# A change to a kernel

A Trainium2 kernel in raw Bass. Each change is traced through the code before it is run; then its result is given, and at the end why.

## The inputs

From the reference program:

~~~python
D_MODEL = 1024
BATCH = 1
SEQ = 2048
DEPTH = 2
CHUNK = 64
MEM_LEN = 256
HEAD_DIM = 64
EPS = 1e-6
A_HEADS = 8
A_KV_HEADS = 2
A_WINDOW = 128
A_WIN_CHUNKS = A_WINDOW // CHUNK
B_HEADS = 8
SB_BLOCK = 128
C_HEADS = 16
C_KV_LATENT = 256
IDX_HEADS = 8
IDX_DIM = 64
C_TOPK_MAX = 256
C_BLOCK = 128
M_HEADS = 4
A_W = A_HEADS * HEAD_DIM
A_KVW = A_KV_HEADS * HEAD_DIM
B_W = B_HEADS * HEAD_DIM
C_W = C_HEADS * HEAD_DIM
M_W = M_HEADS * HEAD_DIM
EVEN_SPLITS = (A_W, A_KVW, A_KVW, A_W, B_W, B_W, B_W, B_W, M_W, M_W)
EVEN_IN = sum(EVEN_SPLITS)
EVEN_OUT = A_W + B_W + M_W
ODD_SPLITS = (C_W, C_KV_LATENT, IDX_HEADS * IDX_DIM, IDX_DIM, IDX_HEADS, C_W, M_W, M_W)
ODD_IN = sum(ODD_SPLITS)
ODD_OUT = C_W + M_W
N_EVEN = (DEPTH + 1) // 2
N_ODD = DEPTH // 2
kernel_name = 'hybrid_swa_stickbreak_dsa_memory_trunk'
_drawn_inputs = setup_inputs
def setup_inputs(seed: int = 0) -> dict:
    key = jax.random.key(seed)
    ks = jax.random.split(key, 20)
    def nrm(k, shape, scale):
        return jax.random.normal(k, shape, jnp.float32) * scale
    return {
        'x': nrm(ks[0], (BATCH, SEQ, D_MODEL), 1.0),
        'mem': nrm(ks[1], (BATCH, MEM_LEN, D_MODEL), 1.0),
        'e_norm': 1.0 + nrm(ks[2], (N_EVEN, D_MODEL), 0.02),
        'e_w_in': nrm(ks[3], (N_EVEN, D_MODEL, EVEN_IN), D_MODEL ** -0.5),
        'e_sinks': nrm(ks[4], (N_EVEN, A_HEADS), 0.5),
        'e_mem_norm': 1.0 + nrm(ks[5], (N_EVEN, D_MODEL), 0.02),
        'e_w_mem_kv': nrm(ks[6], (N_EVEN, D_MODEL, 2 * M_W), D_MODEL ** -0.5),
        'e_w_out': nrm(ks[7], (N_EVEN, EVEN_OUT, D_MODEL), EVEN_OUT ** -0.5),
        'o_norm': 1.0 + nrm(ks[8], (N_ODD, D_MODEL), 0.02),
        'o_w_in': nrm(ks[9], (N_ODD, D_MODEL, ODD_IN), D_MODEL ** -0.5),
        'o_kv_norm': 1.0 + nrm(ks[10], (N_ODD, C_KV_LATENT), 0.02),
        'o_w_uk': nrm(ks[11], (N_ODD, C_KV_LATENT, C_HEADS, HEAD_DIM), C_KV_LATENT ** -0.5),
        'o_w_uv': nrm(ks[12], (N_ODD, C_KV_LATENT, C_HEADS, HEAD_DIM), C_KV_LATENT ** -0.5),
        'o_mem_norm': 1.0 + nrm(ks[13], (N_ODD, D_MODEL), 0.02),
        'o_w_mem_kv': nrm(ks[14], (N_ODD, D_MODEL, 2 * M_W), D_MODEL ** -0.5),
        'o_w_out': nrm(ks[15], (N_ODD, ODD_OUT, D_MODEL), ODD_OUT ** -0.5),
        'final_norm': 1.0 + nrm(ks[16], (D_MODEL,), 0.02),
    }
def setup_inputs(seed=0):
    import zlib
    import numpy as np
    out = dict(_drawn_inputs(seed))
    spreads = {}
    factors = {'e_sinks': 3.945,
     'e_mem_norm': 5.96,
     'o_kv_norm': 8.0,
     'o_mem_norm': 8.0,
     'final_norm': 2.862}
    for name, (base, spread) in spreads.items():
        noise = np.random.default_rng([zlib.crc32(name.encode()), seed]).standard_normal(out[name].shape)
        drawn = base * np.exp(spread * noise) if base else spread * noise
        out[name] = __import__('jax').numpy.asarray(drawn.astype(out[name].dtype))
    for name, factor in factors.items():
        out[name] = (out[name] * factor).astype(out[name].dtype)
    return out
~~~

## The kernel

This version passes the check below. Parts that the changes do not touch are left out, as marked.

~~~python
from contextlib import ExitStack
import concourse.bass as bass
from concourse import mybir
F32 = mybir.dt.float32
BF16 = mybir.dt.bfloat16
F32R = mybir.dt.float32r
I32 = mybir.dt.int32
U32 = mybir.dt.uint32
U8 = mybir.dt.uint8
ALU = mybir.AluOpType
ACT = mybir.ActivationFunctionType
AX_X = mybir.AxisListType.X
P = 128
S = 2048
D = 1024
NT = S // P
HD = 64
EPS = 1e-6
MEM = 256
TOPK = 256
LAT = 256
A_HEADS, B_HEADS, C_HEADS, I_HEADS, M_HEADS = 8, 8, 16, 8, 4
SCALE = HD ** -0.5
# ... lines 24 to 27 left out
BANK = 512
# ... lines 29 to 31 left out
GB = BANK // P
# ... lines 33 to 40 left out
class Scope:
# ... lines 42 to 50 left out
    def __exit__(self, *e):
        if self.taken and e[0] is None:
            with self.nc.Block() as block:
                @block.sync
                def _(sp):
                    numbers = sorted(s.num for s in self.taken)
                    first = numbers[0]
                    for n, after in zip(numbers, numbers[1:] + [None]):
                        if after != n + 1:
                            sp.sem_clear(range(first, n + 1))
                            first = after
# ... lines 62 to 64 left out
    def sb(self, name, shape, dt=F32, side=None):
        return self.ctx.enter_context(self.nc.sbuf_tensor(self.tag + name, shape, dt, side=side))
    def ps(self, name, shape, dt=F32):
        return self.ctx.enter_context(self.nc.psum_tensor(self.tag + name, shape, dt))
    def sem(self, name):
        self.taken.append(self.ctx.enter_context(self.nc.semaphore(self.tag + name)))
        return self.taken[-1]
# ... lines 72 to 91 left out
def make_constants(nc, sc, e_sinks):
# ... lines 93 to 104 left out
    with Scope(nc) as st:
# ... lines 106 to 109 left out
        with nc.Block() as block:
# ... lines 111 to 130 left out
            def _(dve):
                v = nc.vector
                dve.wait_ge(ordered, 1)
                first, second = c.not_after
                for n in range(2):
                    v.tensor_copy(second[n * HD:(n + 1) * HD, :], first[HD:P, :]).then_inc(ordered, 1)
# ... lines 137 to 169 left out
def project(nc, srcT, KT, T, w_fm, nfm, fm_scale, fm_out, tm_jobs, WW=2 * P, beside=None, fetch=(), fetched_from=0, ahead=None):
# ... lines 171 to 180 left out
    with Scope(nc) as sc:
# ... lines 182 to 186 left out
        scale = sc.sb("scale", [P, 2])
# ... lines 188 to 206 left out
        with nc.Block() as block:
# ... lines 208 to 315 left out
            def _(act):
# ... lines 317 to 324 left out
                def step(i, k):
                    nc.scalar.copy(scale[:, k:k + 1], fm_scale[:, bass.ds(i * 2 + k, 1)]).then_inc(scale_set, 1)
# ... lines 327 to 366 left out
def project_halves(nc, hT, late_dram, w_fm, nfm, fm_scale, fm_out, jobs_of, beside, between, ramp):
    KT, WW, TG = D // P, 2 * P, 2
# ... lines 369 to 394 left out
    with Scope(nc) as sc:
# ... lines 396 to 420 left out
        with nc.Block() as block:
# ... lines 422 to 501 left out
            def _(act):
# ... lines 503 to 508 left out
                for e, (u, x) in enumerate(events()):
                    half, n, of_rows = unit(u)
                    if not of_rows:
# ... lines 512 to 514 left out
                        scale = fm_scale[:, n:n + 1]
                        nc.scalar.mul(parts[b][:, 0, :], acc[e % 4][:], scale)
                        nc.scalar.mul(parts[b][:, 1, :].bitcast(F32), acc[e % 4][:], scale).then_inc(raw_made, 1)
# ... lines 518 to 549 left out
def latent_products(nc, c, ckv, gain, w_keys, w_values, kc, vc, search, keys):
    KT, CH, NP, NF, NV = LAT // P, 4, NT // 2, 8, 4
# ... lines 552 to 554 left out
    with Scope(nc) as sc:
# ... lines 556 to 569 left out
        g_in = sc.sem("g_in")
# ... lines 571 to 606 left out
        with nc.Block() as block:
            @block.sync
            def _(sp):
# ... lines 610 to 630 left out
                sp.dma_start(g[:], gain.broadcast_to([P, LAT])).then_inc(g_in, 16)
# ... lines 632 to 654 left out
            def _(act):
# ... lines 656 to 666 left out
                def weights_hi(q):
                    act.wait_ge(w_in[q], 16)
                    nc.scalar.copy(wh[:, piece(q)], raw[:, piece(q)]).then_inc(w_hi, 1)
# ... lines 670 to 673 left out
                def columns(e, k):
# ... lines 675 to 679 left out
                    nc.scalar.copy(parts[f % NR][:, 1, :].bitcast(F32), acc[e % 4][:]).then_inc(raw_made, 1)
                    act.wait_ge(raw_made, f + 1)
                    act.sem_inc(emptied, 1)
                def value_rows(e, k, t):
# ... lines 684 to 687 left out
                    nc.scalar.copy(rows[r % 4][:, t % TG, :], acc[e % 4][:, 0:LAT]).then_inc(emptied, 1)
# ... lines 689 to 728 left out
            def _(dve):
                def mean(q):
                    dve.wait_ge(squared, 2 * q + 2)
                    nc.vector.tensor_scalar(rms[:, 2 * q:2 * q + 2], ss[:, 2 * q:2 * q + 2], 1.0 / LAT, EPS,
                                            ALU.mult, ALU.add).then_inc(mean_made, 1)
                def normalize(q):
# ... lines 735 to 737 left out
                    if q == 0:
                        dve.wait_ge(g_in, 16)
                    for t in range(2 * q, 2 * q + 2):
                        nc.vector.scalar_tensor_tensor(out=cx[:, t, :], in0=cx[:, t, :], scalar=rstd[:, t:t + 1],
                                                       in1=g[:], op0=ALU.mult, op1=ALU.mult).then_inc(normed, 1)
# ... lines 743 to 787 left out
            def _(pe):
                def turn(t):
                    pe.wait_ge(normed, t + 1)
                    if t >= 4:
                        pe.wait_ge(taken, t - 3)
                    for j in range(KT):
                        last = nc.tensor.transpose(tp[t % 4][:, j * P:(j + 1) * P], cx[:, t, j * P:(j + 1) * P],
                                                   c.ident[:])
                    last.then_inc(turned, 1)
# ... lines 797 to 826 left out
def first_norms(nc, c, x, mem, gains, w_keys, w_values, km, vm, hT):
    KT, MT, NX, R, TPB, MH = D // P, MEM // P, NT, 8, 3, MEM
# ... lines 829 to 831 left out
    with Scope(nc) as sc:
# ... lines 833 to 844 left out
        g_in = sc.sems("g_in", 3)
# ... lines 846 to 879 left out
        with nc.Block() as block:
            @block.sync
            def _(sp):
                def rows(q):
                    src = mem if q < 2 else x[(q - 2) * 2 * P:(q - 1) * 2 * P, :]
                    if q >= R // 2:
                        sp.wait_ge(turned, 2 * (q - R // 2) + 2)
                    if q:
                        sp.dma_start(xs[q % (R // 2)][:], src.rearrange("(t p) d -> p t d", p=P)).then_inc(x_in[q], 16)
# ... lines 889 to 903 left out
                sp.dma_start(g[0][:], gains[0].broadcast_to([P, D])).then_inc(g_in[0], 16)
                rows(1)
                sp.dma_start(g[1][:], gains[1].broadcast_to([P, D])).then_inc(g_in[1], 16)
                weights(0)
                rows(2)
                sp.dma_start(g[2][:], gains[2].broadcast_to([P, D])).then_inc(g_in[2], 16)
# ... lines 910 to 939 left out
            def _(act):
# ... lines 941 to 964 left out
                def evacuate(e):
# ... lines 966 to 968 left out
                    if of_keys(e):
                        nc.scalar.copy(parts[e % 4][:, 0, :], acc[e % 2][:, 0:MH])
                        nc.scalar.copy(parts[e % 4][:, 1, :].bitcast(F32), acc[e % 2][:, 0:MH]).then_inc(emptied, 1)
                    else:
                        nc.scalar.copy(parts[e % 4][:, 0, :].bitcast(F32), acc[e % 2][:, 0:MH]).then_inc(emptied, 1)
                    if e >= 1:
                        store(e - 1)
                def hi_part(i):
# ... lines 977 to 979 left out
                    nc.scalar.copy(turned_parts(i)[0], in_bank(i)).then_inc(hi_made, 1)
# ... lines 981 to 998 left out
            def _(dve):
                def mean(q):
                    dve.wait_ge(squared, 2 * q + 2)
                    nc.vector.tensor_scalar(rms[:, 2 * q:2 * q + 2], ss[:, 2 * q:2 * q + 2], 1.0 / D, EPS,
                                            ALU.mult, ALU.add).then_inc(mean_made, 1)
# ... lines 1004 to 1012 left out
                for q in range(NP):
# ... lines 1014 to 1016 left out
                    if q < 3:
                        dve.wait_ge(g_in[q], 16)
# ... lines 1019 to 1028 left out
            def _(pe):
                def turn(i):
                    pe.wait_ge(normed, i + 1)
                    if i >= TPB:
                        pe.wait_ge(evacuated, i - TPB + 1)
                    for j in range(KT):
                        last = nc.tensor.transpose(tp[i % TPB][:, j * P:(j + 1) * P], tile(i)[:, j * P:(j + 1) * P],
                                                   c.ident[:])
                    last.then_inc(turned, 1)
# ... lines 1038 to 1074 left out
        self.j, self.hh, self.b, self.kbs = j, hh, b, kbs
class Group:
    def __init__(self, ui, u, a, m, first, last):
        self.ui, self.u, self.a, self.m, self.first, self.last = ui, u, a, m, first, last
# ... lines 1079 to 1093 left out
TURNS = [[0, 1], [2, 3], *([b] for b in range(NT - 1, 7, -1)), [7, 6], [5, 4]]
BLOCKS = [b for turn in TURNS for b in turn]
def paired_groups(pairs):
    units, out = [], []
    for j in range(pairs):
        for turn, x, b in ((n, x, b) for n, turn in enumerate(TURNS) for x, b in enumerate(turn)):
# ... lines 1100 to 1111 left out
        u.turn_end = done_at[u.turn]
    return units, out
class PairTiles:
    def __init__(self, nc, sc, q_rows, k_rows, vals, gates, side=None, ones=0):
# ... lines 1116 to 1121 left out
        self.g_in = sc.sem("g_in")
# ... lines 1123 to 1138 left out
    def load_values(self, sp, v, p, arrived):
# ... lines 1140 to 1142 left out
        for hh in range(2):
            x0 = hh * self.width
            sp.dma_start(v[:, :, x0:x0 + HD], token_view(self.vals, p * P + hh * HD, HD)).then_inc(arrived, 16)
    def load(self, sp):
        self.load_part(sp, 0, 0)
        self.load_values(sp, self.v, 0, self.v_in)
        sp.dma_start(self.g[:], token_view(self.gates, 0, P)).then_inc(self.g_in, 16)
        for part in (3, 2, 1):
            self.load_part(sp, 0, part)
    def score(self, nc, gs, banks, stop=True):
        for n, (q, k) in enumerate(((0, 2), (1, 2), (0, 3))):
            for g, bank in zip(gs, banks):
                u, half = g.u, slice(g.u.hh * HD, (g.u.hh + 1) * HD)
                query = self.tile(q, u.j, u.b // GB)[half, u.b % GB * P:(u.b % GB + 1) * P]
                last = nc.tensor.matmul(bank[:, 0:g.m * P], query, self.tile(k, u.j, g.a // GB)[half, 0:g.m * P],
                                        start=(n == 0), stop=(n == 2 and stop))
        return last
# ... lines 1160 to 1170 left out
def feed_group(nc, o_ps, pT, v, g, vc, fed, w=HD):
    for x in range(g.m):
        for half in range(2):
            x0 = (g.u.hh * g.m + x) * HD
            last = nc.tensor.matmul(o_ps[half * HD:(half + 1) * HD, 0:w], pT[half][:, x0:x0 + HD],
                                    v[:, g.u.kbs[g.a + x], vc:vc + w],
                                    start=(g.first and x == 0 and g.u.hh == 0), stop=(g.last and x == g.m - 1),
                                    skip_group_check=True)
    last.then_inc(fed, 1)
def sparse_attention(nc, c, fm, kc, vc, gc, y, scores, ahead, tiles):
    slope = slopes(C_HEADS)
    PAIRS, SW = C_HEADS // 2, ahead.width
    units, gs = paired_groups(PAIRS)
    NG, LEAD, EXP_LEAD, R, US, BATCH, TB = len(gs), 16, 6, 16, 32, 4, 8
# ... lines 1185 to 1187 left out
    turns = [[u for u in units if u.turn == n] for n in range(units[-1].turn + 1)]
    ends = [turn[0].turn_end // BATCH for turn in turns]
    freed_at = {part: 1 + max(u.end for u in units[:2 * NT] if u.b == part * GB) for part in (1, 2, 3)}
    made_by = [sum(map(len, turns[:n + 1])) for n in range(len(turns))]
    with Scope(nc) as sc:
        ahead.spare(sc)
        v = [ahead.v, sc.sb("v1", [P, NT, 2 * SW])]
        gt = [ahead.g, sc.sb("g1", [P, NT, 2 * HD])]
        probs = [sc.sb(f"probs{k}", [P, BANK]) for k in range(R)]
        pT = [sc.sb(f"pT{k}", [P, BANK]) for k in range(TB)]
# ... lines 1198 to 1202 left out
        ob = [sc.sb(f"ob{k}", [P, 4 * HD]) for k in range(2)]
# ... lines 1204 to 1206 left out
        o_ps = [sc.ps(f"o{k}", [P, BANK]) for k in range(2)]
        v_in = [ahead.v_in, sc.sem("v_in1")]
        g_in = [ahead.g_in, sc.sem("g_in1")]
# ... lines 1210 to 1219 left out
        fed = sc.sem("fed")
        slopes_set = sc.sem("slopes_set")
        tables_set = sc.sem("tables_set")
        drained = sc.sem("drained")
        out_made = sc.sem("out_made")
        with nc.Block() as block:
            @block.sync
            def _(sp):
                def load_values(p):
                    if p >= 2:
                        sp.wait_ge(fed, (p - 1) * PER_PAIR)
# ... lines 1231 to 1233 left out
                    sp.dma_start(gt[p % 2][:], token_view(gc, p * P, P)).then_inc(g_in[p % 2], 16)
                for p in range(PAIRS):
# ... lines 1236 to 1243 left out
                    if p + 1 < PAIRS:
                        sp.wait_ge(out_made, (p + 1) * 2 * NT)
                        sp.dma_start(token_view(y, p * P, P), gt[p % 2][:]).then_inc(y_stored[p % 2], 16)
                tiles.load_weights(sp)
                p = PAIRS - 1
                for r in range(4):
                    own = slice(-r % 4 * GB, (-r % 4 + 1) * GB)
                    sp.wait_ge(out_made, 2 * p * NT + (r + 1) * 2 * GB)
# ... lines 1252 to 1260 left out
            def _(pe):
                seen = set()
                def score(k):
                    pair = gs[k:k + 2]
                    u = pair[0].u
                    for part in (u.b // GB, pair[0].a // GB):
                        if (u.j, part) not in seen:
                            ahead.wait_part(pe, u.j, part)
                            seen.add((u.j, part))
                    if k >= 4:
                        pe.wait_ge(biased, k - 2)
                    ahead.score(nc, pair, [s_ps[x % 4] for x in (k, k + 1)]).then_inc(scored, 2)
                def turn(n):
                    pe.wait_ge(exp_made, n + 2)
                    for x in range(max(0, n - 2), n):
                        pe.wait_ge(taken[who[x]], nth[x])
                    turn_pair(nc, c, t_ps, [probs[x % R] for x in (n, n + 1)], gs[n:n + 2], turned)
                def feed(n):
                    g = gs[n]
                    u, p = g.u, g.u.j
                    if g.first and u.turn >= 2:
                        pe.wait_ge(drained, u.turn - 1)
# ... lines 1283 to 1289 left out
                    x0 = u.slot * SW
                    feed_group(nc, o_ps[u.turn % 2][:, x0:x0 + SW], [pT[(n - u.hh + x) % TB] for x in range(2)],
                               v[p % 2], g, SW * u.hh, fed, SW)
                for k in range(0, LEAD, 2):
                    score(k)
                for n in range(0, NG, BATCH):
                    turn(n)
                    if n + LEAD < NG:
                        score(n + LEAD)
                        score(n + LEAD + 2)
                    turn(n + 2)
                    if n:
                        for x in range(n - BATCH, n):
                            feed(x)
                for x in range(NG - BATCH, NG):
                    feed(x)
            def copy_out(eng, copy, n):
                if n >= TB:
                    eng.wait_ge(fed, n // 2 * 2 - TB + 2)
                eng.wait_ge(turned, n // 2 * 2 + 2)
                copy(pT[n % TB][:, 0:gs[n].m * P], t_ps[n % 2][:, 0:gs[n].m * P]).then_inc(taken[who[n]], 1)
            @block.scalar
            def _(act):
                def exponential(k):
                    if k >= NG:
                        return
                    g = gs[k]
                    u, us = g.u, g.ui % US
                    if g.first:
                        act.wait_ge(max_made, g.ui // 2 + 1)
                    e = probs[k % R][:, 0:g.m * P]
                    nc.scalar.activation(e, e, ACT.Exp, bias=nmx[:, us:us + 1], scale=slope[2 * u.j + u.hh]
# ... lines 1322 to 1324 left out
                for n in range(0, NG, BATCH):
                    copy_out(act, nc.scalar.copy, n)
                    exponential(n + EXP_LEAD)
                    exponential(n + EXP_LEAD + 1)
                    copy_out(act, nc.scalar.copy, n + 2)
                    copy_out(act, nc.scalar.copy, n + 3)
# ... lines 1331 to 1333 left out
            def _(pool):
# ... lines 1335 to 1337 left out
                for n, turn in enumerate(turns):
                    p, b, w = turn[0].j, min(u.b for u in turn), len(turn) // 2
                    if n % len(TURNS) == 0:
                        pool.wait_ge(g_in[p % 2], (p // 2 + 1) * 16)
                    pool.wait_ge(drained, n + 1)
                    own = gt[p % 2][:, b:b + w, :]
                    nc.gpsimd.tensor_tensor(own, ob[n % 2][:, 0:w * P].rearrange("p (b d) -> p b d", b=w), own,
                                            ALU.mult).then_inc(out_made, len(turn))
            @block.vector
            def _(dve):
# ... lines 1348 to 1352 left out
                def bias(k):
                    if k >= NG:
                        return
                    g = gs[k]
                    u, us = g.u, g.ui % US
                    part = g.part
                    if k >= R:
                        dve.wait_ge(turned, k - R + 1)
                    dve.wait_ge(scored, k + 1)
                    nc.vector.memset(gate[:, k % US:k % US + 1], 0.0)
                    nc.vector.tensor_tensor_reduce(
                        out=probs[k % R][:, 0:g.m * P], in0=s_ps[k % 4][:, 0:g.m * P],
                        in1=scores(u.b)[:, g.a * P:(g.a + g.m) * P], scale=1.0, scalar=NEVER, op0=ALU.add,
                        op1=ALU.max, accum_out=mx[:, us, part:part + 1]).then_inc(biased, 1)
                    if not g.last or u.hh == 0:
                        return
                    dve.wait_ge(biased, k + 1)
                    both = slice(us - 1, us + 1)
# ... lines 1371 to 1374 left out
                    if g.ui == 1:
                        dve.wait_ge(slopes_set, 1)
                    if g.ui >= US:
                        dve.wait_ge(exp_made, units[g.ui - US].end + 1)
                    nc.vector.tensor_tensor(nmx[:, both], m0, neg_slope[:, 2 * u.j:2 * u.j + 2], ALU.mult
                                            ).then_inc(max_made, 1)
                def drain(n):
                    w = len(turns[n])
                    dve.wait_ge(fed, turns[n][0].turn_end + 1)
                    heads = o_ps[n % 2][:, 0:w * SW].rearrange("p (u w) -> p u w", w=SW)
                    if n >= 2:
                        dve.wait_ge(out_made, made_by[n - 2])
                    link(nc.vector.reciprocal(rden[:, n % 2, 0:w], heads[:, :, HD]))
                    nc.vector.tensor_tensor(ob[n % 2][:, 0:w * HD].rearrange("p (u d) -> p u d", d=HD),
                                            heads[:, :, 0:HD],
                                            rden[:, n % 2, 0:w].unsqueeze(2).broadcast_to([P, w, HD]), ALU.mult
                                            ).then_inc(drained, 1)
                def outputs(batch):
                    for n, e in enumerate(ends):
                        if e == batch:
                            drain(n)
                for t in v:
                    nc.vector.memset(t[:, :, HD:SW], 1.0)
                    ins = nc.vector.memset(t[:, :, SW + HD:2 * SW], 1.0)
                ins.then_inc(tables_set, 1)
                for k in range(LEAD):
                    bias(k)
                for n in range(0, NG, BATCH):
                    copy_out(dve, nc.vector.tensor_copy, n + 1)
                    bias(n + LEAD)
                    bias(n + LEAD + 1)
                    outputs(n // BATCH - 2)
                    bias(n + LEAD + 2)
                    bias(n + LEAD + 3)
                outputs(NG // BATCH - 2)
                outputs(NG // BATCH - 1)
# ... lines 1411 to 1421 stand in the diff
    for u in units:
        wide = len(u.kbs) * P
        if at + wide > CAP:
            at = 0
        base.append(at)
        at += wide
    col = [base[g.ui] + g.a * P for g in gs]
    def last_reader(k):
        lo, hi = col[k], col[k] + gs[k].m * P
        old = [n for n in range(k) if gs[n].ui != gs[k].ui and col[n] < hi and lo <= col[n] + gs[n].m * P - gs[n].first]
        return old[-1] if old else None
    with Scope(nc) as sc:
        ahead.spare(sc)
# ... lines 1435 to 1446 stand in the diff
        first_stored = sc.sem("first_stored")
        last_stored = sc.sem("last_stored")
        scored = sc.sem("scored")
        kept = sc.sem("kept")
        ones_set = sc.sem("ones_set")
        scanned = sc.sem("scanned")
        broken = sc.sem("broken")
# ... lines 1454 to 1459 stand in the diff
            def _(sp):
                def load_values(p):
                    if p >= 2:
                        sp.wait_ge(fed, (p - 1) * PER_PAIR)
                    sp.dma_start(v[p % 2][:], token_view(vals, p * P, P)).then_inc(v_in[p % 2], 16)
                    if p >= 2:
                        sp.wait_ge(y_stored[p % 2], p // 2 * 16)
                    sp.dma_start(gt[p % 2][:], token_view(gates, p * P, P)).then_inc(g_in[p % 2], 16)
                for p in range(PAIRS):
                    if p + 1 < PAIRS:
                        if p:
                            sp.wait_ge(scored, p * PER_PAIR)
                        ahead.load_part(sp, p + 1, 0)
                        load_values(p + 1)
                        for part in (3, 2, 1):
                            sp.wait_ge(scored, p * PER_PAIR + freed_at[part])
                            ahead.load_part(sp, p + 1, part)
                    if p + 1 < PAIRS:
                        sp.wait_ge(out_made, (p + 1) * 2 * NT)
                        sp.dma_start(token_view(y_dram, A_HEADS * HD + p * P, P), gt[p % 2][:]
# ... lines 1480 to 1482 left out
                for r in range(4):
                    own = slice(-r % 4 * GB, (-r % 4 + 1) * GB)
                    sp.wait_ge(out_made, 2 * p * NT + (r + 1) * 2 * GB)
                    sp.dma_start(token_view(y_dram, A_HEADS * HD + p * P, P)[:, own, :], gt[p % 2][:, own, :]
                                 ).then_inc(last_stored if r else first_stored, 16)
                    if r == 1:
                        sp.wait_ge(first_stored, 16)
                        tiles.load_rows(sp)
                for k in range(2):
                    sp.wait_ge(y_stored[k], 16 * len(range(k, PAIRS - 1, 2)))
                sp.wait_ge(last_stored, 48)
            @block.tensor
            def _(pe):
                seen = set()
                def score(k):
                    pair = gs[k:k + 2]
                    u = pair[0].u
                    for part in (u.b // GB, pair[0].a // GB):
                        if (u.j, part) not in seen:
# ... lines 1502 to 1508 stand in the diff
                        for x, bank in enumerate(banks):
                            half = slice(HD * x, HD * x + HD)
                            for part in range(2):
                                k0 = w - P + part * HD
                                ins = nc.tensor.matmul(bank[:, k0:k0 + HD], c.not_after[part][half, :],
                                                       c.masked[half, :], start=False, stop=(part == 1))
                    ins.then_inc(scored, 2)
                def turn(n):
                    pe.wait_ge(broken, n + 2)
                    if n:
                        pe.wait_ge(taken, n)
                    turn_pair(nc, c, t_ps, [share[x % R] for x in (n, n + 1)], gs[n:n + 2], turned)
# ... lines 1521 to 1541 stand in the diff
                for x in range(NG - BATCH, NG):
                    feed(x)
            @block.scalar
            def _(act):
                def keep(k):
                    if k >= NG:
# ... lines 1548 to 1571 stand in the diff
                    if g.first:
                        nc.gpsimd.memset(share[k % R][:, w:w + 1], 0.0)
# ... lines 1574 to 1579 stand in the diff
                dve.wait_ge(ones_set, 1)
                def scan(k):
                    if k >= NG:
                        return
                    g = gs[k]
                    w = g.m * P
                    old = last_reader(k)
                    if old is not None:
                        dve.wait_ge(broken, old + 1)
                    start = ones[:, 0:1]
                    if not g.first:
                        dve.wait_ge(scanned, k - 1)
# ... lines 1592 to 1623 stand in the diff
        self.scales, self.window, self.head = scales, window, head
    parts = ((0, 2 * P), (2 * P, 6 * P), (6 * P, 10 * P), (10 * P, S))
    def keys(self, b):
        if not self.window:
            return 0, 2
        return (0, 1) if b == 0 else (b - 1, 2)
def short_attention(nc, c, sets, ahead, keys=None):
    HS = 4
    W = 2 * P
    NS, NPT = len(sets), len(HeadSet.parts)
    NQ = NS * NT
    NP = 2 * NQ
    LEAD, R, US = 4, 4, 4
    per = 2 * NT
    with Scope(nc) as sc:
        NB = min(NS, 2)
# ... lines 1640 to 1643 left out
        gt = [sc.sb(f"g{k}", [P, NT, W]) for k in range(NB)]
        probs = [sc.sb(f"probs{k}", [P, BANK]) for k in range(R)]
        pT = [sc.sb(f"pT{k}", [P, BANK]) for k in range(R)]
# ... lines 1647 to 1656 left out
        ob = [sc.sb(f"ob{k}", [P, W]) for k in range(2)]
        s_ps = [sc.ps(f"s{k}", [P, 2 * BANK]) for k in range(2)]
        t_ps = [sc.ps(f"t{k}", [P, BANK]) for k in range(2)]
        o_ps = [sc.ps(f"o{k}", [P, BANK]) for k in range(2)]
        part_in = [sc.sems(f"part_in{k}_", NPT) for k in range(NS)]
        v_in = [sc.sems(f"v_in{k}_", NPT) for k in range(NS)]
        g_in = [sc.sems(f"g_in{k}_", NPT) for k in range(NS)]
# ... lines 1664 to 1671 left out
        fed = sc.sem("fed")
        out_made = sc.sem("out_made")
        gated = sc.sem("gated")
# ... lines 1675 to 1678 left out
        with nc.Block() as block:
            @block.sync
            def _(sp):
                def load(si):
# ... lines 1683 to 1685 left out
                    for a, (x0, x1) in enumerate(d.parts):
                        for half in range(2):
                            rows = slice(half * HD, half * HD + HD)
# ... lines 1689 to 1697 left out
                        if a == 0 and si >= NB:
                            sp.wait_ge(fed, (si - NB + 1) * per)
                            sp.wait_ge(y_stored[si - NB], 32)
                        own = slice(x0 // P, x1 // P)
                        if d.window:
                            sp.dma_start(v[t][:, own.start * HD:own.stop * HD].rearrange("p (b n) -> p b n", n=HD),
                                         d.v[:, own, :]).then_inc(v_in[si][a], 16)
                        elif a == 0:
                            sp.dma_start(v[t][:, 0:2 * W].rearrange("p (b n) -> p b n", b=2), d.v).then_inc(v_in[si][a], 16)
                        sp.dma_start(gt[t][:, own, :], d.gate[:, own, :]).then_inc(g_in[si][a], 16)
                def store(si, a):
                    rows = slice(a * NT // 2, (a + 1) * NT // 2)
                    sp.wait_ge(gated, si * NT + (a + 1) * NT // 2)
                    sp.dma_start(sets[si].y[:, rows, :], gt[si % NB][:, rows, :]).then_inc(y_stored[si], 16)
# ... lines 1712 to 1725 left out
            def _(pe):
                def score(p):
                    n, j, si, b = where(p)
                    d, t = sets[si], si % NB
                    kb, m = d.keys(b)
                    w = m * P
                    if p == 0:
                        pe.wait_ge(tables, 1)
                    for a, (x0, _) in enumerate(d.parts):
                        if j == 0 and b * P == x0:
                            pe.wait_ge(part_in[si][a], 96 if d.window or a == 0 and not keys else 32)
                    if keys and p == 0:
                        pe.wait_ge(keys.keys_in, 64)
                    if p >= LEAD:
                        pe.wait_ge(exp_made, p - LEAD + 1)
                    bank = s_ps[n % 2][:, j * BANK:(j + 1) * BANK]
                    both = d.window and m == 2
                    if both:
                        nc.tensor.matmul(bank, identr[:], windows[:].rearrange("p a w -> p (a w)"),
                                         start=True, stop=False)
                    for x in range(2):
                        out = bank[:, x * W:x * W + w]
                        if d.window and not both:
                            nc.tensor.matmul(out, identr[:], windows[:, 0, W - w:W], start=True, stop=False)
                        k0 = kb * P if d.window else (2 * j + x) * W
                        qb = q[t][:, 2 * j + x, b * P:b * P + P]
                        nc.tensor.matmul(out, qb, kh[t][:, k0:k0 + w], start=not d.window, stop=False)
                        last = nc.tensor.matmul(out, qb, kl[t][:, k0:k0 + w], start=False,
                                                stop=(x == 1 or not both))
                    last.then_inc(scored, 1)
                def turn(p):
                    n, j, si, b = where(p)
                    m = sets[si].keys(b)[1]
                    pe.wait_ge(exp_made, p + 1)
                    if p >= 2:
                        pe.wait_ge(taken_v if j else taken_s, p // 2)
                    for x in range(2):
                        for k in range(m):
                            at = x * W + k * P
                            last = nc.tensor.transpose(t_ps[j][:, at:at + P], probs[p % R][:, at:at + P], c.ident[:])
                    last.then_inc(turned, 1)
                def feed(p):
# ... lines 1768 to 1771 left out
                    if j == 0 and n >= 2:
                        pe.wait_ge(out_made, n - 1)
# ... lines 1774 to 1785 left out
                    last.then_inc(fed, 1)
# ... lines 1787 to 1795 left out
            def copy_out(eng, copy, p, taken):
                n, j, si, b = where(p)
                w = sets[si].keys(b)[1] * P
                eng.wait_ge(turned, p + 1)
                if p >= R:
                    eng.wait_ge(fed, p - R + 1)
                copy(pT[p % R][:].rearrange("p (x w) -> p x w", x=2)[:, :, 0:w],
                     t_ps[j][:].rearrange("p (x w) -> p x w", x=2)[:, :, 0:w]).then_inc(taken, 1)
            @block.scalar
            def _(act):
                def exponential(p):
# ... lines 1807 to 1813 left out
                    if p >= R:
                        act.wait_ge(turned, p - R + 1)
# ... lines 1816 to 1829 left out
            def _(pool):
                for n in range(NQ):
                    si, b = n // NT, n % NT
                    for a, (x0, _) in enumerate(HeadSet.parts):
                        if b * P == x0:
                            pool.wait_ge(g_in[si][a], 16)
                    pool.wait_ge(out_made, n + 1)
                    nc.gpsimd.tensor_tensor(gt[si % NB][:, b, :], ob[n % 2][:], gt[si % NB][:, b, :], ALU.mult
                                            ).then_inc(gated, 1)
            @block.vector
            def _(dve):
# ... lines 1841 to 1862 left out
                def output(n):
                    d, us = sets[n // NT], n % US
                    dve.wait_ge(exp_made, 2 * n + 2)
                    total = rsum[:, us, :]
                    if d.window:
                        total = den[:, us, :]
                        link(nc.vector.tensor_tensor(total, rsum[:, us, :], esink[:, us, :], ALU.add))
                    link(nc.vector.reciprocal(rden[:, us, :], total))
                    dve.wait_ge(fed, 2 * n + 2)
                    if n >= 2:
                        dve.wait_ge(gated, n - 1)
                    nc.vector.tensor_tensor(ob[n % 2][:].rearrange("p (x d) -> p x d", x=HS),
                                            o_ps[n % 2][:, 0:W].rearrange("p (x d) -> p x d", x=HS),
                                            rden[:, us, :].unsqueeze(2).broadcast_to([P, HS, HD]), ALU.mult
                                            ).then_inc(out_made, 1)
# ... lines 1878 to 1880 left out
                nc.vector.tensor_scalar(nsink[:], c.sink[:], -1.0, None, ALU.mult).then_inc(tables, 1)
# ... lines 1882 to 1891 left out
def index_scores(nc, c, fm, scores, ahead):
    pieces = [(b, a, m) for b in range(2, NT) for a, m in chunks(b + 1, PB)]
    per_head = len(pieces)
    units = [(h, b, a, m) for h in range(I_HEADS) for b, a, m in pieces]
    with Scope(nc) as sc:
# ... lines 1897 to 1908 left out
        with nc.Block() as block:
# ... lines 1910 to 1918 left out
            def _(pe):
# ... lines 1920 to 1923 left out
                for ui, (h, b, a, m) in enumerate(units):
# ... lines 1925 to 1928 left out
                    if ui >= 4:
                        pe.wait_ge(clipped, ui - 3)
# ... lines 1931 to 1934 left out
            def _(act):
                for ui, (h, b, a, m) in enumerate(units):
                    act.wait_ge(scored, ui + 1)
                    if ui >= 4:
                        act.wait_ge(added, ui - 3)
# ... lines 1940 to 1942 left out
            def _(dve):
# ... lines 1944 to 1947 left out
                nc.vector.tensor_scalar(w[:], s_ps[3][:, 0:P], IDX_SCALE, None, ALU.mult).then_inc(w_made, 1)
                dve.wait_ge(w_made, 1)
                for ui, (h, b, a, m) in enumerate(units):
                    dst, src = scores(b)[:, a * P:(a + m) * P], pos[ui % 4][:, 0:m * P]
                    weight = w[:, h * NT + b:h * NT + b + 1]
                    dve.wait_ge(clipped, ui + 1)
                    if h == 0:
                        nc.vector.tensor_scalar(dst, src, weight, None, ALU.mult).then_inc(added, 1)
                    else:
                        dve.wait_ge(added, ui - per_head + 1)
                        nc.vector.scalar_tensor_tensor(out=dst, in0=src, scalar=weight, in1=dst,
                                                       op0=ALU.mult, op1=ALU.add).then_inc(added, 1)
class Search:
    B0 = TOPK // P
    NB = NT - B0
# ... lines 1963 to 2116 left out
    def __init__(self, nc, sc, y_dram, w_out, side=None):
# ... lines 2118 to 2127 left out
def out_project(nc, c, y_dram, w_out, resid, gain, ahead, h_dst=None, early=None, late_dram=None, out=None):
    KY, KD = YW // P, D // P
    XN = 1 if early else 2
    with Scope(nc) as sc:
# ... lines 2132 to 2145 left out
        o_ps = [sc.ps(f"o{k}", [P, D]) for k in range(2)]
# ... lines 2147 to 2149 left out
        g_in = sc.sem("g_in")
# ... lines 2151 to 2173 left out
        with nc.Block() as block:
            @block.sync
            def _(sp):
# ... lines 2177 to 2194 left out
                sp.dma_start(g[:], gain.broadcast_to([P, D])).then_inc(g_in, 16)
# ... lines 2196 to 2275 left out
            def _(act):
                def weights_hi(j):
                    act.wait_ge(w_in[j], 16)
                    nc.scalar.copy(wh[:, j, :], raw[j % len(raw)][:]).then_inc(w_hi, 1)
                def y_hi_part(n):
# ... lines 2281 to 2283 left out
                    nc.scalar.copy(yTh[n % 2][:], t_ps[:, 0:YW]).then_inc(y_hi, 1)
# ... lines 2285 to 2314 left out
            def _(dve):
# ... lines 2316 to 2323 left out
                def residual(n):
                    dve.wait_ge(summed, 2 * n + 2)
                    dve.wait_ge(x_in[n % 3], n // 3 * 16 + 16)
                    nc.vector.tensor_tensor(h[n % 3][:], o_ps[n % 2][:], h[n % 3][:], ALU.add).then_inc(added, 1)
                def normalize(n):
# ... lines 2329 to 2334 left out
                    if n == 0:
                        dve.wait_ge(g_in, 16)
                    nc.vector.scalar_tensor_tensor(out=xn[n % XN][:], in0=h[n % 3][:], scalar=rstd[:, n:n + 1],
                                                   in1=g[:], op0=ALU.mult, op1=ALU.mult).then_inc(normed, 1)
# ... lines 2339 to 2370 left out
def trunk(nc, a, out):
# ... lines 2372 to 2399 left out
    with Scope(nc) as top:
# ... lines 2401 to 2409 left out
        with Scope(nc) as sc:
# ... lines 2411 to 2415 left out
            first = Scope(nc)
            tiles = FirstTiles(nc, first, y0, a["e_w_out"][0])
            stick_breaking(nc, c, fm0, vb, gb, y0, ahead, tiles)
        w, scale, QC = a["o_w_in"][0], c.fm_scale1, FM1["qc"]
# ... lines 2420 to 2429 left out
        with Scope(nc) as sc:
# ... lines 2431 to 2467 left out
            ahead = PairTiles(nc, sc, [fm1[n, q0:q0 + C_HEADS * HD, :] for n in range(2)], [kc[n] for n in range(2)],
                              vc, gc, ones=1)
            short_attention(nc, c, [memory_heads(fm1, km1, vm1, gm1, y1, C_HEADS * HD)], ahead, keys)
            held.close()
            first = Scope(nc)
# ... lines 2473 to 2498 left out
~~~

## The check

Each version is built for the chip and then run in the instruction-level simulator with its race detector on. The run must end, and the outputs must be finite and agree with the reference within bounds. A version can fail by a data race, a semaphore race, a deadlock, NaN or inf, wrong values, a read of memory that it has not written, or a refusal by the build. The simulator fills memory that was never written with NaN and refuses most reads of bytes that still belong to an earlier tile. The race detector takes semaphore waits and drains, with what follows from them, as order. Queue order serves between TensorE's matmuls and transposes, except in the row-tile case below; on another engine it does not order a compute instruction's write after an earlier compute instruction's read, whatever the distance. It also counts as data races, when nothing orders them, two engines on one PSUM bank and 32-partition quadrant, reads included; two matmuls from different row tiles of one tiling mode into one bank and quadrant; and two Pool instructions in which different Q7 cores both read or both write the same 16 partitions, the cores being counted from each operand's start partition. A wait on an engine's compute instruction covers its earlier compute instructions. Most reads of SBUF or PSUM bytes last written under another tensor's name are refused, padding included.

## Change 1, to the kernel above

~~~diff
--- before.py
+++ after.py
@@ -1411,11 +1411,12 @@
 def stick_breaking(nc, c, fm, vals, gates, y_dram, ahead, tiles):
     PAIRS = B_HEADS // 2
     units, gs = paired_groups(PAIRS)
-    NG, LEAD, SCAN_LEAD, R, BATCH, TB = len(gs), 8, 6, 12, 4, 8
+    NG, LEAD, SCAN_LEAD, R, BATCH, TB, KR, OB, GATE_LAG = len(gs), 12, 8, 12, 4, 8, 12, 4, 4
     PER_PAIR = NG // PAIRS
     CAP = 4 * S
     assert PER_PAIR % BATCH == 0
-    ends = [u.turn_end // BATCH for u in units]
+    turns = [[u for u in units if u.turn == n] for n in range(units[-1].turn + 1)]
+    ends = [turn[0].turn_end // BATCH for turn in turns]
     freed_at = {part: 1 + max(u.end for u in units[:2 * NT] if u.b == part * GB) for part in (1, 2, 3)}
     made_by = [sum(1 for u in units if u.turn <= n) for n in range(units[-1].turn + 1)]
     base, at = [], 0
@@ -1435,12 +1436,14 @@
         v = [ahead.v, sc.sb("v1", [P, NT, 2 * HD])]
         gt = [ahead.g, sc.sb("g1", [P, NT, 2 * HD])]
         share = [sc.sb(f"share{k}", [P, BANK]) for k in range(R)]
-        ones = sc.sb("ones", [P, BANK])
+        kept_rows = [sc.sb(f"kept{k}", [P, BANK]) for k in range(KR)]
         left = sc.sb("left", [P, CAP])
+        ob = [sc.sb(f"ob{k}", [P, 4 * HD]) for k in range(OB)]
         pT = [sc.sb(f"pT{k}", [P, BANK]) for k in range(TB)]
         z_ps = [sc.ps(f"z{k}", [P, BANK]) for k in range(4)]
+        ones = sc.ps("ones", [P, BANK])
         t_ps = [sc.ps(f"t{k}", [P, BANK]) for k in range(2)]
-        o_ps = [sc.ps(f"o{k}", [P, BANK]) for k in range(2)]
+        o_ps = sc.ps("o", [P, BANK])
         v_in = [ahead.v_in, sc.sem("v_in1")]
         g_in = [ahead.g_in, sc.sem("g_in1")]
         y_stored = sc.sems("y_stored", 2)
@@ -1454,6 +1457,7 @@
         turned = sc.sem("turned")
         taken = sc.sem("taken")
         fed = sc.sem("fed")
+        drained = sc.sem("drained")
         out_made = sc.sem("out_made")
         with nc.Block() as block:
             @block.sync
@@ -1502,7 +1506,7 @@
                             ahead.wait_part(pe, u.j, part)
                             seen.add((u.j, part))
                     if k >= 4:
-                        pe.wait_ge(scanned, k - 2)
+                        pe.wait_ge(kept, k - 2)
                     banks, first, w = [z_ps[x % 4] for x in (k, k + 1)], pair[0].first, pair[0].m * P
                     ins = ahead.score(nc, pair, banks, stop=not first)
                     if first:
@@ -1521,21 +1525,22 @@
                 def feed(n):
                     g = gs[n]
                     u, p = g.u, g.u.j
-                    if g.first and u.turn >= 2:
-                        pe.wait_ge(out_made, made_by[u.turn - 2])
+                    if g.first and u.turn >= 1:
+                        pe.wait_ge(drained, u.turn)
                     if n % (PER_PAIR) == 0:
                         pe.wait_ge(v_in[p % 2], (p // 2 + 1) * 16)
                     if n % 2 == 0:
                         pe.wait_ge(taken, n + 2)
                     x0 = u.slot * HD
-                    feed_group(nc, o_ps[u.turn % 2][:, x0:x0 + HD], [pT[(n - u.hh + x) % TB] for x in range(2)], v[p % 2], g, HD * u.hh, fed)
+                    feed_group(nc, o_ps[:, u.turn % 2 * 4 * HD + x0:u.turn % 2 * 4 * HD + x0 + HD], [pT[(n - u.hh + x) % TB] for x in range(2)], v[p % 2], g, HD * u.hh, fed)
                 for k in range(0, LEAD, 2):
                     score(k)
                 for n in range(0, NG, BATCH):
-                    for a in range(n, n + BATCH, 2):
-                        turn(a)
-                        if a + LEAD < NG:
-                            score(a + LEAD)
+                    turn(n)
+                    if n + LEAD < NG:
+                        score(n + LEAD)
+                        score(n + LEAD + 2)
+                    turn(n + 2)
                     if n:
                         for x in range(n - BATCH, n):
                             feed(x)
@@ -1548,24 +1553,60 @@
                         return
                     w = gs[k].m * P
                     act.wait_ge(scored, k + 1)
-                    nc.scalar.activation(z_ps[k % 4][:, 0:w], z_ps[k % 4][:, 0:w], ACT.Sigmoid, scale=-SCALE
+                    if k >= KR:
+                        act.wait_ge(scanned, k - KR + 1)
+                    nc.scalar.activation(kept_rows[k % KR][:, 0:w], z_ps[k % 4][:, 0:w], ACT.Sigmoid, scale=-SCALE
                                          ).then_inc(kept, 1)
                 def copy_out(n):
                     if n >= TB:
                         act.wait_ge(fed, n // 2 * 2 - TB + 2)
                     act.wait_ge(turned, n // 2 * 2 + 2)
                     nc.scalar.copy(pT[n % TB][:, 0:gs[n].m * P], t_ps[n % 2][:, 0:gs[n].m * P]).then_inc(taken, 1)
+                def drain(n):
+                    w = len(turns[n]) * HD
+                    x0 = n % 2 * 4 * HD
+                    act.wait_ge(fed, turns[n][0].turn_end + 1)
+                    if n >= OB:
+                        act.wait_ge(out_made, made_by[n - OB])
+                    nc.scalar.copy(ob[n % OB][:, 0:w], o_ps[:, x0:x0 + w]).then_inc(drained, 1)
+                def drains(batch, within):
+                    for n, e in enumerate(ends):
+                        if e == batch and within == (turns[n][0].turn_end % BATCH != BATCH - 1):
+                            drain(n)
                 for k in range(LEAD):
                     keep(k)
                 for n in range(0, NG, BATCH):
-                    for a in range(n, n + BATCH, 2):
-                        copy_out(a)
-                        copy_out(a + 1)
-                        keep(a + LEAD)
-                        keep(a + LEAD + 1)
+                    copy_out(n)
+                    copy_out(n + 1)
+                    drains(n // BATCH - 2, False)
+                    keep(n + LEAD)
+                    keep(n + LEAD + 1)
+                    copy_out(n + 2)
+                    copy_out(n + 3)
+                    drains(n // BATCH - 1, True)
+                    keep(n + LEAD + 2)
+                    keep(n + LEAD + 3)
+                drains(NG // BATCH - 2, False)
+                drains(NG // BATCH - 1, True)
+                drains(NG // BATCH - 1, False)
             @block.gpsimd
             def _(pool):
+                def gated(n):
+                    turn = turns[n]
+                    p, first, w = turn[0].j, min(u.b for u in turn), len(turn) // 2
+                    if n % len(TURNS) == 0:
+                        pool.wait_ge(g_in[p % 2], (p // 2 + 1) * 16)
+                    pool.wait_ge(drained, n + 1)
+                    own = gt[p % 2][:, first:first + w, :]
+                    nc.gpsimd.tensor_tensor(own, ob[n % OB][:, 0:w * P].rearrange("p (b d) -> p b d", b=w), own,
+                                            ALU.mult).then_inc(out_made, len(turn))
+                def gates_behind(batch):
+                    for n, e in enumerate(ends):
+                        if e == batch:
+                            gated(n)
                 for k, g in enumerate(gs):
+                    if k % BATCH == 0:
+                        gates_behind(k // BATCH - GATE_LAG)
                     w = g.m * P - g.first
                     if k >= R:
                         pool.wait_ge(turned, k - R + 1)
@@ -1574,6 +1615,8 @@
                     pool.wait_ge(scanned, k + 1)
                     nc.gpsimd.tensor_tensor(share[k % R][:, 0:w], left[:, col[k] + 1:col[k] + 1 + w],
                                             left[:, col[k]:col[k] + w], ALU.subtract).then_inc(broken, 1)
+                for batch in range(NG // BATCH - GATE_LAG, NG // BATCH):
+                    gates_behind(batch)
             @block.vector
             def _(dve):
                 nc.vector.memset(ones[:], 1.0).then_inc(ones_set, 1)
@@ -1592,32 +1635,15 @@
                         start = left[:, col[k] + w:col[k] + w + 1]
                     dve.wait_ge(kept, k + 1)
                     nc.vector.tensor_tensor_scan(out=left[:, col[k]:col[k] + w][:, ::-1],
-                                                 data0=z_ps[k % 4][:, 0:w][:, ::-1], data1=ones[:, 0:w],
+                                                 data0=kept_rows[k % KR][:, 0:w][:, ::-1], data1=ones[:, 0:w],
                                                  initial=start, op0=ALU.mult, op1=ALU.min).then_inc(scanned, 1)
-                def output(ui):
-                    u = units[ui]
-                    p = u.j
-                    if ui % (2 * NT) == 0:
-                        dve.wait_ge(g_in[p % 2], (p // 2 + 1) * 16)
-                    dve.wait_ge(fed, u.turn_end + 1)
-                    cc = slice(HD * u.hh, HD * u.hh + HD)
-                    x0 = u.slot * HD
-                    nc.vector.tensor_tensor(gt[p % 2][:, u.b, cc], o_ps[u.turn % 2][:, x0:x0 + HD],
-                                            gt[p % 2][:, u.b, cc], ALU.mult).then_inc(out_made, 1)
-                def outputs(batch):
-                    for ui, e in enumerate(ends):
-                        if e == batch:
-                            output(ui)
                 for k in range(SCAN_LEAD):
                     scan(k)
                 for n in range(0, NG, BATCH):
                     scan(n + SCAN_LEAD)
                     scan(n + SCAN_LEAD + 1)
-                    outputs(n // BATCH - 2)
                     scan(n + SCAN_LEAD + 2)
                     scan(n + SCAN_LEAD + 3)
-                outputs(NG // BATCH - 2)
-                outputs(NG // BATCH - 1)
 class HeadSet:
     def __init__(self, q, k, v, gate, y, scales, window, head):
         self.q, self.k, self.v, self.gate, self.y = q, k, v, gate, y
~~~

### Trace

1. Hunks in order.
   - Constants: LEAD 8→12, SCAN_LEAD 6→8, new KR=12, OB=4, GATE_LAG=4. `ends` is now per turn.
   - Buffers: `ones` moves from SBUF to PSUM. New `kept_rows` (12 × [128,512]) and `ob` (4 × [128,256]). `o_ps` goes from two banks to one.
   - New semaphore `drained`.
   - PE: `score` waits on `kept` instead of `scanned`; `feed` waits on `drained` and writes one of two 256-column halves; the loop is reordered.
   - ACT: sigmoid goes to `kept_rows`; `drain` is added.
   - Pool: `gated` is added.
   - DVE: scan sources change; `output` is removed.

2. PSUM count. z takes 4, `ones` 1, t 2, o 1, making 8 banks as before (4+2+2). `[P, BANK]` in fp32 is 2 KiB, one bank each.

3. SBUF. The printed buffers of this scope are share 24576, kept 24576, left 32768, pT 16384, v1 8192, g1 8192 and ob 4096 bytes: 118784 bytes (116 KiB), up 26 KiB. The `ahead` and `FirstTiles` sizes are left out, so the full total cannot be formed. `sparse_attention` prints probs 32 KiB, pT 16, g1 8, v1 above 8 and ob 2, beside `scores`, which DVE addresses on chip for whole block rows, and its own `PairTiles`. That is a comparable load; no printed line shows an overflow.

4. Operand rules for the scan. data0 is `kept_rows` in SBUF, data1 is `ones` in PSUM, and the initial is `ones[:, 0:1]` or a `left` column. The Trainium skill's PSUM page lets a VectorE instruction take one tensor input from PSUM and does not count pointer scalars. There is one PSUM tensor here. The memset into `ones` is fp32, so the 4-byte write rule holds, and `dve.wait_ge(ones_set, 1)` precedes the scans. Only DVE touches that bank.

5. z banks. `score(k)` overwrites banks k%4 and (k+1)%4, last read by keep(k-4) and keep(k-3). `pe.wait_ge(kept, k - 2)` covers keeps 0..k-3. The scan no longer reads z, so dropping `scanned` leaves no reader uncovered.

6. `kept_rows`. keep(12) reuses slot 0 and waits `scanned` ≥ 1, so scan 0 has ended. In general `k - KR + 1` covers scan k-12. Scan k waits `kept` k+1. Both directions are ordered.

7. Does the single `o_ps` bank let PE write one half while ACT reads the other? That would be a bank conflict although the columns differ. `if g.first and u.turn >= 1: pe.wait_ge(drained, u.turn)` makes turn 1 wait for one drain, turn 2 for two: every earlier turn is drained before the first write of the next. The other side is `act.wait_ge(fed, turns[n][0].turn_end + 1)`, so the drain starts after the turn's last feed. `paired_groups` loops turn by turn, which keeps a turn's groups together. PE and ACT therefore alternate on the bank. The two halves are not actually used at the same time.

8. Written bits. `start` at a block's first hh=0 feed clears the bank's bits over the quadrants it writes. The other half has been drained, so nothing live is lost. Blocks inside one turn shared a bank before too, and column offsets reach at most 256+4·64=512.

9. Does that strict wait deadlock? With groups of up to 4 key blocks, a pair has turns of 4, 4, 8×4, 6×4, 8, 8 groups: PER_PAIR 80, NG 320. Turn ends in pair 0 are 3, 7, 15, 23, 31, 39, 45, 51, 57, 63, 71, 79.
   - End at position 3, e.g. 3 (batch 0): PE feeds 0..3 in its iteration n=4. ACT drains at n=8 after copy_out(8), copy_out(9). Feed 4 comes in PE's n=8, after turn(10), which needs `taken` 10, and those copies precede the drain.
   - End at 45 (batch 11, position 1): feeds 44..47 run in PE's n=48, and feed 46 waits `drained` 7. ACT runs `drains(11, True)` at n=48 after copy_out(51). That copy needs turn(50), issued before the feeds, and `fed` 44. No cycle.
   - Last turn, groups 312..319: feed 312 waits the drain for 311 (batch 77), which ACT issues at n=316. Tail calls drain batch 79.

10. Drain order. Iteration i handles batch i-2 with ends at position 3, then batch i-1 with earlier ends. Turns ending 45, 51, 57, 63 drain at i=12, 14, 15, 17. The order is monotone, so `drained` n+1 really means turn n, and every end is covered once.

11. Scores and keeps. PE at n scores n+12 and n+14, needing `kept` n+10 and n+12; ACT's previous iterations supply keeps through n+11. keep(n+12..15) then needs those scores. It also needs `scanned` n+1..n+4, and DVE has scanned n+8 or more by then. This progresses.

12. Pool lag. `gated` for batch e is issued before k=4(e+4). It needs the drain at ACT iteration e+2 at the latest, which asks for `broken` up to 4e+10; Pool has issued through 4e+15. The drain's wait for `out_made` of turn n-4 concerns a turn whose end lies at least 6 batches earlier (e.g. 15-9, 17-11, 20-14, 21-15). Pool passes that gate at batch e(n)-2 or sooner, already required by ACT's copies. The tail covers batches 76..79.

13. The `left` ring. scan(k) may wait `broken` of an older group, and Pool may meet a gate before it. That gate needs only groups at least 6 older than the one Pool is about to break, and keeps older still, so no edge returns to scan(k).

14. `ob` and `gt`. Drain n waits `made_by[n - OB]` before overwriting slot n%4; Pool waits `drained` n+1 before reading. Each `out_made` adds len(turn), 2 or 4, giving 32 per pair, which matches SP's `(p + 1) * 2 * NT`. `g_in` is now awaited by Pool at the first of each 12 turns. Slots fill as (block, head), lowest block first, if `u.slot` is laid out so; that line is left out. The passing `sparse_attention` reads slots from `paired_groups` with the same rearrangement. The drain copies exactly 2 or 4 written slots.

15. Late `out_made` and SP. SP loads pair p+1's parts and values before waiting for pair p's outputs. Pool's last gate of pair p falls at group 12 of pair p+1, when PE has scored at most about group 19 of it. Pair p+2 is not needed yet, so SP does not block the chain.

16. Removed DVE block. Its waits were on `g_in` and `fed`; Pool takes `g_in`, ACT takes `fed`. Pool touches only SBUF, and both its tensors start at partition 0, so no Q7 cores cross.

17. Weighing. The riskiest new access is ACT's drain in the bank PE feeds, closed by `pe.wait_ge(drained, u.turn)` together with the `fed` wait. The remaining doubt is SBUF space and the left-out slot order. The forecast is that the version passes.

Verdict before the run: it passes the check (chance of passing: 88 in 100).

### Result

The version passed the check. It also gave the right result on a Trainium2 chip.

## Why change 1 passed

A near version deadlocked:

~~~text
DeadlockException: Deadlock detected!
simulate(): machine quiescent with 7 timeline(s) still parked — deadlock:
  Core 0: PE waits for ACT, ACT waits for PE.
  The program has branches, so an instruction said to be still to come may never run.
  Core 0: PE is stuck at I-8828 (EventSemaphore, just before kernel.py:1175): s10_drained (Sem236) is 6 and must be >= 7. ACT I-14481 (TensorCopy, kernel.py:1571) would add 1, but comes 4 instructions after I-14475, where ACT is stuck; 41 more instructions would add to it.
[cut]
~~~

From that version to this one:

~~~diff
--- before.py
+++ after.py
@@ -1570,7 +1570,7 @@
                         act.wait_ge(out_made, made_by[n - OB])
                     nc.scalar.copy(ob[n % OB][:, 0:w], o_ps[:, x0:x0 + w]).then_inc(drained, 1)
-                def drains(batch):
+                def drains(batch, within):
                     for n, e in enumerate(ends):
-                        if e == batch:
+                        if e == batch and within == (turns[n][0].turn_end % BATCH != BATCH - 1):
                             drain(n)
                 for k in range(LEAD):
@@ -1579,13 +1579,15 @@
                     copy_out(n)
                     copy_out(n + 1)
-                    drains(n // BATCH - 2)
+                    drains(n // BATCH - 2, False)
                     keep(n + LEAD)
                     keep(n + LEAD + 1)
                     copy_out(n + 2)
                     copy_out(n + 3)
+                    drains(n // BATCH - 1, True)
                     keep(n + LEAD + 2)
                     keep(n + LEAD + 3)
-                drains(NG // BATCH - 2)
-                drains(NG // BATCH - 1)
+                drains(NG // BATCH - 2, False)
+                drains(NG // BATCH - 1, True)
+                drains(NG // BATCH - 1, False)
             @block.gpsimd
             def _(pool):
~~~

The tight place is the single `o_ps` bank. `pe.wait_ge(drained, u.turn)` lets no feed of a new turn start before ACT has copied out all earlier turns. Recounted with groups of up to 4 key blocks (the lines that cut the groups are left out), a pair's turns end at groups 3, 7, 15, 23, 31, 39, 45, 51, 57, 63, 71, 79.

The ends at 45 and 57 fall second in their batch of four. PE's iteration n=48 feeds 44 to 47, and feed 46, first of turn 7, needs `drained` 7. In this version ACT issues that drain in its own n=48, through `drains(n // BATCH - 1, True)`. Of PE's iteration n=48 it needs the scores and turns, which precede those feeds, and feeds 44 and 45.

The near version drained batch 11 only at n=52, after `copy_out(n)`. That copy waits for `turned` 54, made by PE's turn(52), which stands behind the blocked feed 46. The message agrees: PE waits at `drained` 6, needing 7, and ACT's adding copy comes 4 instructions after the one where it is stuck. That this stuck instruction is copy_out(52)'s wait on `turned` is likely; the message does not name its semaphore.

Ends that close a batch can keep the later drain, because the next turn's first feed is then in PE's next iteration. The rule comes from the code's issue order and is confirmed by the message.

The trace in hindsight. The forecast was right. Step 9 decided it: it worked the end at 45, feed 46 and `drained` 7, exactly where the near version stopped. Step 7 supplied the wait that makes the bank safe.

One false count, step 15: "scored at most about group 19". Before the gate at k=92, `broken` can reach 92, so PE can pass turn(88) and score through group 103, group 23 of pair p+1. Its conclusion stands, since for p = 0 pair p+2 starts at group 160.

Step 13's "keeps older still" is false too. Pool meets the gate for batch e before group 4e+16, but on ACT that gate's drain stands behind keeps up to group 4e+19 (4e+17 for an end inside a batch), which are newer. Its conclusion stands: those keeps wait only for scans through 4e+7 and for scores that stand behind PE turns needing `broken` up to 4e+6, and any `broken` that such a scan or turn waits for belongs to an older group, which Pool has already issued.

Step 3 could form no SBUF total. Steps 7, 8 and 14 rested partly on left-out lines of `paired_groups` for group order and slots. The pass settles these doubts for this build and run.

To carry over. When two turns come to share one accumulator bank behind a drain semaphore, take each turn end that falls inside a batch. Check that its drain stands on the draining engine before any wait for work that the feeding engine issues after the blocked feed.
